# A change to a kernel

A Trainium2 kernel in Tile. Each change is traced through the code before it is run; then its result is given, and at the end why.

## The inputs

From the reference program:

~~~python
D_MODEL = 1024
BATCH = 1
SEQ = 1024
DEPTH = 1
CHUNK = 64
Q_BLOCK = 128
A_HEADS = 8
A_HEAD_DIM = 64
A_WIDTH = A_HEADS * A_HEAD_DIM
IDX_HEADS = 4
IDX_DIM = 64
TOPK_MAX = 256
REL_BUCKETS = 32
REL_MAX_DIST = 128
SSM_GROUPS = 16
SSM_GROUP_CH = 16
SSM_WIDTH = SSM_GROUPS * SSM_GROUP_CH
SSM_STATE = 64
DT_MIN = 0.001
DT_MAX = 0.1
MEM_TOKENS = 256
MEM_HEADS = 4
MEM_HEAD_DIM = 64
MEM_WIDTH = MEM_HEADS * MEM_HEAD_DIM
N_BRANCHES = 3
FFN_DIM = 2816
NORM_EPS = 1e-6
IN_SPLITS = (A_WIDTH, A_HEAD_DIM, A_HEAD_DIM, IDX_HEADS * IDX_DIM, IDX_DIM, IDX_HEADS,
             SSM_WIDTH, MEM_WIDTH, N_BRANCHES * D_MODEL)
W_IN_COLS = (A_WIDTH + 2 * A_HEAD_DIM + IDX_HEADS * IDX_DIM + IDX_DIM + IDX_HEADS
             + SSM_WIDTH + MEM_WIDTH + N_BRANCHES * D_MODEL)
kernel_name = 'hybrid_dsa_s5_memory_macaron_block'
~~~

The reference program's inputs, by name, type and shape:

~~~text
x: float32 [1, 1024, 1024]
mem: float32 [1, 256, 1024]
ffn1_norm: float32 [1, 1024]
ffn1_w_in: float32 [1, 1024, 5632]
ffn1_w_out: float32 [1, 2816, 1024]
mix_norm: float32 [1, 1024]
w_in: float32 [1, 1024, 4548]
a_q_gain: float32 [1, 64]
a_k_gain: float32 [1, 64]
rel_bias: float32 [32, 8]
w_o_a: float32 [1, 512, 1024]
ssm_lambda_re: float32 [1, 16, 64]
ssm_lambda_im: float32 [1, 16, 64]
ssm_log_dt: float32 [1, 16]
ssm_b_re: float32 [1, 16, 64, 16]
ssm_b_im: float32 [1, 16, 64, 16]
ssm_c_re: float32 [1, 16, 16, 64]
ssm_c_im: float32 [1, 16, 16, 64]
ssm_d: float32 [1, 256]
w_glu: float32 [1, 256, 2048]
mem_norm: float32 [1, 1024]
w_mem_kv: float32 [1, 1024, 512]
m_q_gain: float32 [1, 64]
m_k_gain: float32 [1, 64]
w_o_m: float32 [1, 256, 1024]
w_out: float32 [1, 1024, 1024]
ffn2_norm: float32 [1, 1024]
ffn2_w_in: float32 [1, 1024, 5632]
ffn2_w_out: float32 [1, 2816, 1024]
final_norm: float32 [1, 1024]
~~~

## The kernel

This version passes the check below. Parts that the changes do not touch are left out, as marked.

~~~python
from contextlib import ExitStack, contextmanager
import concourse.bass as bass
import concourse.tile as tile
from concourse import mybir
from concourse._compat import with_exitstack
F32 = mybir.dt.float32
F16 = mybir.dt.float16
BF = mybir.dt.bfloat16
I32 = mybir.dt.int32
AF = mybir.ActivationFunctionType
OP = mybir.AluOpType
AX = mybir.AxisListType
PSUM = bass.MemoryType.PSUM
DRAM = bass.MemoryType.DRAM
P = 128
S = 1024
# ... lines 17 to 20 left out
NF = FFN // P
# ... lines 22 to 42 left out
class Engine:
    def __init__(self, model, name, engine):
        self.model, self.name, self.engine = model, name, engine
    def __getattr__(self, op):
        f = getattr(self.engine, op)
        def emit(*a, **k):
            r = f(*a, **k)
            self.model.count(self.name, op, [x for x in list(a) + list(k.values()) if isinstance(x, bass.AP)],
# ... lines 51 to 53 left out
class Model:
# ... lines 55 to 63 left out
    def tile(self, t, bufs):
        ring = self.slots.setdefault(t.tensor.slot_key(), [])
        ring.append(t.tensor.name)
        if len(ring) > bufs:
            self.ring[t.tensor.name] = self.last.get(ring[-bufs - 1], 0.0)
        return t
    def grains(self, ap):
# ... lines 71 to 73 left out
        size, row = mybir.dt.size(ap.dtype), ap.ap[0][0]
        lo = (ap.offset % row if row else ap.offset) * size
        hi = lo + sum((c - 1) * st for st, c in list(ap.ap)[1:]) * size
# ... lines 77 to 94 left out
        at = max([self.t[e]] + [self.ring.get(a.tensor.name, 0.0) for a in outs])
# ... lines 96 to 174 left out
class WBlock:
# ... lines 176 to 178 left out
        self.stage, self.at = 0, 0.0
    def rows_ready(self):
        return all(g.rows is None or g.rows.done for g in self.segs)
# ... lines 182 to 192 left out
    def sumsq(self):
        kb, nc = self.kb, self.kb.nc
        for g in self.segs:
            g.ss = kb.small.tile([P, 3], F32, name="wss", tag="wss", bufs=8)
            if g.rows is not None:
                g.rq = kb.small.tile([P, g.nk], F32, name="wrq", tag="wrq", bufs=4)
                for k in range(g.nk):
                    nc.scalar.activation(kb.junk(g.cols), g.w[:, k], AF.Square, accum_out=g.rq[:, k:k + 1])
                g.nss = 1
            else:
                g.nss = 0
                for c0 in range(0, g.n, S):
                    c1 = min(g.n, c0 + S)
                    nc.scalar.activation(kb.junk(c1 - c0), g.f[:, c0:c1], AF.Square, accum_out=g.ss[:, g.nss:g.nss + 1])
# ... lines 207 to 279 left out
class Rows:
# ... lines 281 to 285 left out
    def put(self, k, src, view=lambda a: a):
# ... lines 287 to 289 left out
        nc.scalar.activation(view(kb.junk(S)), src, AF.Square, accum_out=t[:, 0:1])
# ... lines 291 to 298 left out
class Builder:
# ... lines 300 to 325 left out
    def psum(self, name, mm, ms, lg=0, ao=0):
        with self.tc.tile_pool(name=name, bufs=1, space=PSUM) as self.ps:
            self.n_ps = {"mm": mm, "ms": ms, "lg": lg, "ao": ao}
            yield self.ps
    def bank(self, tag, dt=F32):
        n = self.n_ps[tag]
        return self.nc.tile(self.ps.tile([P, 2048 // mybir.dt.size(dt)], dt, name=tag, tag=tag, bufs=n), n)
    def mm(self):
        return self.bank("mm")
    def ms(self):
        return self.bank("ms")
# ... lines 337 to 353 left out
    def exp(self, out, x, pool, tag):
        nc = self.nc
        sh = list(x.shape)
        t = [pool.tile(sh, F32, name=f"ex{i}", tag=f"ex{i}{tag}") for i in range(3)]
# ... lines 358 to 379 left out
    def load_gains(self, gains):
# ... lines 381 to 383 left out
        for i, g in enumerate(gains):
            nc.sync.dma_start(rows[i * ND:(i + 1) * ND], g.rearrange("o (k p) -> (o k) p", p=P))
        pt = self.ms()
# ... lines 387 to 390 left out
        for i in range(n):
            nc.scalar.activation(self.junk(ND), self.gcol[:, i], AF.Square, scale=32.0, accum_out=ss[:, i:i + 1])
        pt = self.ms()
# ... lines 394 to 402 left out
    def head_gains(self, gq, gk, name):
        nc = self.nc
        r = self.small.tile([P, 2, 64], F32, name="hgr", tag="hgr", bufs=2)
        for i, g in enumerate((gq, gk)):
            nc.scalar.dma_start(r[:, i], g.to_broadcast([P, 64]))
        row = self.const.tile([P, 64], F32, name=name)
# ... lines 409 to 420 left out
    def load_x(self, x, xa, xd, pool):
# ... lines 422 to 428 left out
        for half in range(2):
            v = self.small.tile([P, 4], F32, name="nv", tag="nv", bufs=2)
            y = self.small.tile([P, 4], F32, name="ny", tag="ny", bufs=2)
            for i in range(4):
                nc.scalar.activation(self.junk(D), xt[4 * half + i], AF.Square, accum_out=v[:, i:i + 1])
# ... lines 434 to 442 left out
            for k in range(ND):
                pt = self.bank("lg")
# ... lines 445 to 457 left out
    def rstd_row(self, ss, n_out):
        nc = self.nc
        n = HT // P
        pt = self.ms()
# ... lines 462 to 468 left out
        pr = self.bank("lg")
# ... lines 470 to 490 left out
    def square_add(self, ss, x, first):
        nc = self.nc
        if first:
            nc.scalar.activation(sp(ss), x, AF.Square)
        else:
            sq = self.t2("sq")
            nc.scalar.activation(sp(sq), x, AF.Square)
            nc.vector.tensor_tensor(ss, ss, sq, op=OP.add)
    def matmul3(self, out, w, x, nk, swap=False, ks=None):
        nc = self.nc
        for k in range(nk) if ks is None else ks:
            for i, (a, b) in enumerate(((0, 0), (1, 0), (0, 1)) if swap else ((0, 0), (0, 1), (1, 0))):
# ... lines 503 to 516 left out
    def ffn_in(self, name, pool, a, rows, xa, before=None):
# ... lines 518 to 520 left out
        for i, (f, half) in enumerate(self.head_order(NF)):
# ... lines 522 to 543 left out
    def out_stage(self, blocks, rows, new_xo, xd_in, per, m, done):
# ... lines 545 to 551 left out
        for i, (d, half) in enumerate(order):
# ... lines 553 to 565 left out
            yield from done(d, half, acc, w, xo.pop((d, half)), (k1 - k0) * 0.648)
# ... lines 567 to 576 left out
    def bias_strip(self, rel_bias, pool):
# ... lines 578 to 580 left out
        row = pool.tile([8, 384], F32, name="rbrow")
# ... lines 582 to 587 left out
        pt = self.ms()
# ... lines 589 to 601 left out
        for h in range(0, 8, 2):
# ... lines 603 to 605 left out
            nc.scalar.activation(o, pt, AF.Copy, scale=self.ca[:, 0:1])
# ... lines 607 to 610 left out
        pt = self.ms()
# ... lines 612 to 614 left out
    def key_parts(self, pool, k, n, out, scale=None):
# ... lines 616 to 625 left out
        for j in range(2):
            pt = self.bank("ms", F16)
            for i in range(n):
                nc.tensor.transpose(pt[:, i * P:(i + 1) * P], kh[:, i, j].rearrange("p a d -> p (a d)"), self.ident_h)
            o = out(j)
            src = pt[:, 0:n * P]
            if len(o.shape) > 2:
                src = src.rearrange("p (i h n) -> p i h n", i=2, h=n // 2)
            nc.scalar.activation(o, src, AF.Copy)
            yield None
    def mem_kv(self, pool, mem, w):
        nc = self.nc
        t = pool.tile([P, 2, D], F32, name="mt")
        nc.gpsimd.dma_start(t, mem.rearrange("(i p) d -> p i d", p=P))
        wt = [pool.tile([P, ND, 256], F32, name="mw"), t.rearrange("p i d -> p (i d)").rearrange("p (k c) -> p k c", k=ND)]
        nc.gpsimd.dma_start(wt[0], w[:, 0:256].rearrange("(k p) c -> p k c", p=P))
        ss = self.small.tile([P, 2], F32, name="mss", bufs=1)
        y = self.small.tile([P, 2], F32, name="msy", bufs=1)
        yield "dep"
        for i in range(2):
            nc.scalar.activation(self.junk(D), t[:, i], AF.Square, accum_out=ss[:, i:i + 1])
        nc.vector.tensor_scalar(ss, ss, 1.0 / D, EPS, op0=OP.mult, op1=OP.add)
        self.rsqrt(y, ss, "m")
        for i in range(2):
            nc.vector.tensor_scalar(t[:, i], t[:, i], y[:, i:i + 1], None, op0=OP.mult)
        yield "dep"
        mT = pool.tile([P, ND, 256], F32, name="mT")
        for k in range(0, ND, 2):
            pt = self.ms()
            for j in range(2):
                for i in range(2):
                    nc.tensor.transpose(pt[:, (2 * j + i) * P:(2 * j + i + 1) * P],
                                        t[:, i, (k + j) * P:(k + j + 1) * P], self.ident)
            for j in range(2):
                nc.scalar.activation(mT[:, k + j], pt[:, j * 256:(j + 1) * 256], AF.Copy,
                                     scale=self.gcol[:, 4, k + j:k + j + 1])
            yield None
        nc.gpsimd.dma_start(wt[1], w[:, 256:512].rearrange("(k p) c -> p k c", p=P))
        yield "dep"
        kt = pool.tile([P, 2, 4, 64], F32, name="mkt")
        mk = pool.tile([P, 2, 4, 2, P], F16, name="mkp")
        mv = pool.tile([P, 2, 256], F32, name="mvp")
        self.mk = self.dram.tile([P, 2, 4, 2, P], F16, name="mk")
        self.mv = self.dram.tile([P, 2, 256], F32, name="mv")
        for j in range(2):
            for i in range(2):
                pt = self.ms()
                for k in range(ND):
                    nc.tensor.matmul(pt[:, 0:256], mT[:, k, i * P:(i + 1) * P], wt[j][:, k], start=k == 0, stop=k == ND - 1)
                o = kt[:, i].rearrange("p h d -> p (h d)") if j == 0 else mv[:, i]
                nc.scalar.activation(o, pt[:, 0:256], AF.Copy)
                yield None
            if j == 0:
                sq = pool.tile([P, 8, 64], F32, name="msq")
                k8 = kt.rearrange("p i h d -> p (i h) d")
                self.head_norm(k8, 8, sq)
                nc.vector.tensor_tensor(k8, k8, self.ggm[:, None, :].to_broadcast([P, 8, 64]), op=OP.mult)
                yield "dep"
                yield from self.key_parts(pool, k8, 8, lambda p: mk[:, p].rearrange("p h i n -> p i h n"))
                nc.gpsimd.dma_start(self.mk, mk)
        nc.gpsimd.dma_start(self.mv, mv)
        sv = self.small.tile([P, 1], F32, name="msv", bufs=1)
        nc.scalar.activation(self.junk(HT), mv.rearrange("p i c -> p (i c)"), AF.Square, accum_out=sv)
        yield "dep"
        self.cross_pow2(sv, 1, self.mvs)
        nc.vector.tensor_scalar(self.mvs[:, 2:3], self.mvs[:, 0:1], INV_MUL, None, op0=OP.mult)
        yield None
    def s5_load(self, pool, lam_re, lam_im, log_dt, b_re, b_im, c_re, c_im, d):
        nc = self.nc
        NQ, C = 8, 16
        tile_ = lambda n, sh: pool.tile(sh, F32, name="p" + n)
        rows, ldt, d_t = tile_("rows", [16, P]), tile_("ldt", [8, 2]), tile_("d", [16, 16])
        bs = [tile_(f"b{i}", [P, NQ, C]) for i in range(2)]
        cs_in = [tile_(f"ci{i}", [P, P]) for i in range(2)]
        nc.gpsimd.dma_start(rows[0:8], lam_re.rearrange("(q r) p -> q (r p)", r=2))
        nc.gpsimd.dma_start(rows[8:16], lam_im.rearrange("(q r) p -> q (r p)", r=2))
        nc.gpsimd.dma_start(ldt, log_dt.rearrange("(q r) -> q r", r=2))
        for i, (b, c) in enumerate(((b_re, c_re), (b_im, c_im))):
            nc.gpsimd.dma_start(bs[i], b.rearrange("(q r) p c -> (r p) q c", r=2))
            for r in range(2):
                nc.gpsimd.dma_start(cs_in[i][:, r * 64:(r + 1) * 64], c.rearrange("(q r) c p -> r q c p", r=2)[r])
        nc.gpsimd.dma_start(d_t, d.rearrange("(g c) -> g c", c=16))
        self.s5_in = rows, ldt, bs, cs_in, d_t
    def s5_params(self, pool):
# ... lines 710 to 722 stand in the diff
        nc.vector.tensor_copy(dt8, dte[:, :, None].to_broadcast([8, 2, 64]))
        yield "dep"
        pt = self.ms()
        nc.tensor.transpose(pt[:, 0:16], rows, self.ident[:16, :16])
        nc.tensor.transpose(pt[:, 16:24], dt8.rearrange("q r p -> q (r p)"), self.ident[:8, :8])
        lam = tile_("lam", [P, 3, NQ])
        nc.vector.tensor_copy(lam.rearrange("p a q -> p (a q)"), pt[:, 0:24])
        lr, li, dt = lam[:, 0], lam[:, 1], lam[:, 2]
        pt = self.ms()
        for i in range(2):
            nc.tensor.transpose(pt[:, i * P:(i + 1) * P], cs_in[i], self.ident)
        nc.tensor.transpose(pt[0:16, 2 * P:2 * P + 16], d_t, self.ident[:16, :16])
        cs = [tile_(f"c{i}", [P, NQ, C]) for i in range(2)]
        for i in range(2):
            nc.vector.tensor_copy(cs[i].rearrange("p q c -> p (q c)"), pt[:, i * P:(i + 1) * P])
        dT = tile_("dT", [16, 16])
        nc.vector.tensor_copy(dT, pt[0:16, 2 * P:2 * P + 16])
        yield "dve"
        s8 = lambda n: tile_(n, [P, NQ])
        x, mag, th, k = s8("x"), s8("mag"), s8("th"), s8("k")
        self.mul(x, lr, dt)
        self.exp(mag, x, pool, "b")
        self.mul(th, li, dt)
        nc.vector.tensor_scalar(k, th, 0.15915494309189535, MAGIC, op0=OP.mult, op1=OP.add)
        nc.vector.tensor_scalar(k, k, -MAGIC, None, op0=OP.add)
        for c in TWO_PI:
            nc.vector.scalar_tensor_tensor(th, k, -c, th, op0=OP.mult, op1=OP.add)
        nc.vector.tensor_scalar(th, th, -PI, PI, op0=OP.max, op1=OP.min)
        yield "dve"
        E = tile_("e", [P, 2, NQ])
        cth, sth = E[:, 0], E[:, 1]
        nc.scalar.activation(sth, th, AF.Sin)
        nc.scalar.activation(cth, th, AF.Sin, scale=0.5)
        self.mul(cth, cth, cth)
        nc.vector.tensor_scalar(cth, cth, -2.0, 1.0, op0=OP.mult, op1=OP.add)
        PW = tile_("pw", [P, L + 1, 2, NQ])
        nc.vector.memset(PW[:, 0, 0], 1.0)
        nc.vector.memset(PW[:, 0, 1], 0.0)
        self.mul(PW[:, 1, 0], mag, cth)
        self.mul(PW[:, 1, 1], mag, sth)
        t = tile_("t8", [P, 4, NQ])
        for n in (1, 2, 4):
            w = [PW[:, n:n + 1, j].to_broadcast([P, n, NQ]) for j in range(2)]
            a = [PW[:, 1:n + 1, j] for j in range(2)]
            self.cmul([PW[:, n + 1:2 * n + 1, j] for j in range(2)], w, a, t[:, 0:n])
        yield "dve"
        den, a1, f0, f1, u = s8("den"), s8("a1"), s8("f0"), s8("f1"), s8("u")
        self.mul(den, lr, lr)
        self.mul(u, li, li)
        nc.vector.tensor_tensor(den, den, u, op=OP.add)
        nc.vector.reciprocal(den, den)
        ar, ai = PW[:, 1, 0], PW[:, 1, 1]
        nc.vector.tensor_scalar(a1, ar, -1.0, None, op0=OP.add)
        self.mul(f0, a1, lr)
        self.mul(u, ai, li)
        nc.vector.tensor_tensor(f0, f0, u, op=OP.add)
        self.mul(f0, f0, den)
        self.mul(f1, ai, lr)
        self.mul(u, a1, li)
        nc.vector.tensor_tensor(f1, f1, u, op=OP.subtract)
        self.mul(f1, f1, den)
        bb = [tile_(f"bb{i}", [P, NQ, C]) for i in range(2)]
        big = [tile_(f"big{i}", [P, NQ, P]) for i in range(2)]
        tb = tile_("bigt", [P, NQ, P])
        bc = lambda a: a[:, :, None].to_broadcast([P, NQ, C])
        self.cmul(bb, [bc(f0), bc(f1)], bs, tb[:, :, 0:C])
        yield "dve"
        v = lambda a, n: a[:, :, n * C:(n + 1) * C]
        for n in range(L):
            w = [bc(PW[:, n, j]) for j in range(2)]
            self.cmul([v(b, n) for b in big], w, bb, v(tb, n))
            yield "dve"
        cn = tile_("cn", [P, NQ, C])
        nc.vector.tensor_scalar(cn, cs[1], -1.0, None, op0=OP.mult)
        yield "dep"
        for q in range(0, NQ, 2):
            pt = self.ms()
            for j in range(2):
                for i in range(2):
# ... lines 802 to 808 stand in the diff
        for r in range(2):
            rs = slice(r * 64, (r + 1) * 64)
            pt = self.ms()
            for q in range(NQ):
                o = pt[:, q * C:(q + 1) * C]
                nc.tensor.matmul(o, big[0][rs, q], cs[0][rs, q], start=True, stop=False)
                nc.tensor.matmul(o, big[1][rs, q], cn[rs, q], start=False, stop=True)
            nc.vector.tensor_copy(mr[:, r], pt[:, 0:P].rearrange("p (q c) -> p q c", c=C))
        dd = tile_("dd", [16, 16, C])
        nc.vector.tensor_tensor(dd, self.ident[:16, None, :16].to_broadcast([16, 16, C]),
# ... lines 819 to 825 stand in the diff
            self.cmul([v(b, n) for b in big], w, cs, v(tb, n))
# ... lines 827 to 833 stand in the diff
            self.mul(u, e[0], e[0])
            self.mul(u2, e[1], e[1])
            nc.vector.tensor_tensor(u, u, u2, op=OP.add)
            nc.vector.tensor_scalar(u, u, -0.5, 1.5, op0=OP.mult, op1=OP.add)
            self.mul(e[0], e[0], u)
            self.mul(e[1], e[1], u)
        e = [cth, sth]
        sq = [s8("sq0"), s8("sq1")]
        for i in range(3):
            self.mul(mag, mag, mag)
        for i in range(3):
            self.cmul(sq, e, e, u)
            unit(sq)
            e, sq = sq, e
        yield "dve"
        tab = [tile_(f"tab{i}", [P, NQ, P]) for i in range(2)]
        nc.vector.memset(tab[0][:, :, 0:1], 1.0)
        nc.vector.memset(tab[1][:, :, 0:1], 0.0)
        n = 1
        while n < P:
            w = [a[:, :, None].to_broadcast([P, NQ, n]) for a in e]
            self.cmul([a[:, :, n:2 * n] for a in tab], w, [a[:, :, 0:n] for a in tab], tb[:, :, 0:n])
            n *= 2
            if n < P:
                self.cmul(sq, e, e, u)
                unit(sq)
                e, sq = sq, e
            yield "dve"
        big0 = big[0]
        self.mul(tb, tab[0], tab[0])
        self.mul(big0, tab[1], tab[1])
        nc.vector.tensor_tensor(tb, tb, big0, op=OP.add)
        nc.vector.tensor_scalar(tb, tb, -0.5, 1.5, op0=OP.mult, op1=OP.add)
# ... lines 867 to 876 stand in the diff
        nc.scalar.activation(sq, x, AF.Square)
        v = self.small.tile([P, n], F32, name="hv", tag="hv", bufs=2)
        y = self.small.tile([P, n], F32, name="hy", tag="hy", bufs=2)
        nc.vector.tensor_reduce(v, sq, axis=AX.X, op=OP.add)
        nc.vector.tensor_scalar(v, v, 1.0 / 64, EPS, op0=OP.mult, op1=OP.add)
        self.rsqrt(y, v, "h")
        nc.vector.tensor_tensor(x, x, y[:, :, None].to_broadcast([P, n, 64]), op=OP.mult)
    def query_turn(self, xh, out):
        nc = self.nc
        for i0 in range(0, xh.shape[1], 8):
            pt = self.bank("ms", F16)
            for i in range(8):
                nc.tensor.transpose(pt[:, i * P:(i + 1) * P], xh[:, i0 + i].rearrange("p a d -> p (a d)"), self.ident_h)
            nc.scalar.activation(out(i0), pt.rearrange("p (t h n) -> p t h n", t=2, h=4), AF.Copy)
            yield None
    def tok_unit(self, w, n, tok):
        self.stream.begin(w)
        o = self.mm()
        for k0 in range(0, ND, 4):
            self.matmul3(o[:, 0:n], tok, lambda i, k: w.hl[:, i, k, 0:n], ND, swap=True, ks=range(k0, k0 + 4))
            if k0 == 0:
                yield None
        self.stream.end(w)
        return o
    def feat_unit(self, w, c0, hv, half):
        self.stream.begin(w)
        o = self.mm()
        for k0 in range(0, ND, 4):
            self.matmul3(o, lambda i, k: w.hl[:, i, k, c0:c0 + P], lambda i, k: hv[:, k, i, half * HT:(half + 1) * HT], ND,
                         ks=range(k0, k0 + 4))
            if k0 == 0:
                yield None
        self.stream.end(w)
        return o
    def idx_main(self, w, hv):
        nc = self.nc
        for half in range(2):
            yield f"h2.{half}"
            xh = self.hp.tile([P, 16, 2, 64], F16, name="xh", tag="xh", bufs=2)
            self.qh[half] = xh
            for i in range(4):
                t = 4 * half + i
                o = yield from self.tok_unit(w, 324, lambda j, k: hv[:, k, j, t * P:(t + 1) * P])
                ss = self.small.tile([P, 3], F32, name="qss", tag="qss", bufs=2)
                nc.scalar.activation(self.junk(256), o[:, 0:256], AF.Square, accum_out=ss[:, 0:1])
                self.pow2(ss[:, 0:1], ss[:, 1:2], ss[:, 2:3])
                nc.vector.tensor_scalar(self.wi[:, 1, t], ss[:, 1:2].to_broadcast([P, 4]), INV_MUL / 16, w.inv,
                                        op0=OP.mult, op1=OP.mult)
                x = xh[:, 4 * i:4 * i + 4]
                ov = o[:, 0:256].rearrange("p (h d) -> p h d", h=4)
                nc.scalar.activation(x[:, :, 0], ov, AF.Copy, scale=ss[:, 2:3])
                nc.vector.scalar_tensor_tensor(x[:, :, 1], ov, ss[:, 2:3], x[:, :, 0], op0=OP.mult, op1=OP.subtract)
                nc.scalar.activation(self.kf[:, t], o[:, 256:320], AF.Copy)
                nc.scalar.activation(self.junk(64), o[:, 256:320], AF.Square, accum_out=self.kss[:, t:t + 1])
                nc.scalar.activation(self.wi[:, 0, t], o[:, 320:324], AF.Copy, scale=w.inv)
                if t % 2:
                    self.sched.fire(f"qi{t // 2}")
                if t == 7:
                    self.sched.fire("ki")
                yield None
    def idx_side(self, pool, w):
        nc = self.nc
        qT = pool.tile([P, 8, 4, P], F16, name="qiT")
        kT = pool.tile([P, 2, S], F16, name="kiT")
        for j in range(4):
            yield f"qi{j}"
            x = self.qh[j // 2][:, 8 * (j % 2):8 * (j % 2) + 8]
            yield from self.query_turn(x, lambda i: qT[:, 2 * j:2 * j + 2])
        self.sched.fire("qt")
        yield "ki"
        sc = self.small.tile([P, 3], F32, name="ksc", bufs=1)
        self.cross_pow2(self.kss, 8, sc)
        nc.vector.tensor_scalar(sc[:, 2:3], sc[:, 0:1], INV_MUL, w.inv, op0=OP.mult, op1=OP.mult)
        nc.vector.scalar_tensor_tensor(self.wi[:, 0], self.wi[:, 0], sc[:, 2:3], self.wi[:, 1], op0=OP.mult, op1=OP.mult)
        yield "dep"
        yield from self.key_parts(pool, self.kf, 8, lambda p: kT[:, p], scale=sc[:, 1:2])
        yield "dep"
        for b in TOPK_ORDER:
            W = P * (b + 1)
            wk = self.wk[b]
            for c0 in range(0, W, HT):
                c1 = min(W, c0 + HT)
                n = c1 - c0
                for h in range(4):
                    pt = self.bank("lg")
# ... lines 962 to 976 left out
    def bit_step(self, thr, k, up, d):
# ... lines 978 to 984 left out
        old = self.bit30.to_broadcast(list(thr.shape)) if k is None else thr
        nc.vector.tensor_tensor(thr, old, d, op=OP.bitwise_xor)
    def topk_act(self):
# ... lines 988 to 993 left out
        for i, b in enumerate(blocks):
# ... lines 995 to 997 left out
        for k in [None] + list(range(30, -1, -1)):
            for i, b in enumerate(blocks):
# ... lines 1000 to 1010 left out
        nc.vector.tensor_copy(lo, d)
        nc.vector.tensor_scalar(e, hi, 32768.0, 2.0, op0=OP.is_ge, op1=OP.mult)
        nc.vector.scalar_tensor_tensor(lo, lo, -1.0, e, op0=OP.add, op1=OP.add)
        nc.vector.tensor_scalar(e, lo, 0.0, None, op0=OP.is_lt)
        nc.vector.scalar_tensor_tensor(e, lo, 65536.0, e, op0=OP.is_ge, op1=OP.subtract)
        nc.vector.tensor_tensor(hi, hi, e, op=OP.add)
        nc.vector.scalar_tensor_tensor(lo, e, -65536.0, lo, op0=OP.mult, op1=OP.add)
        nc.vector.tensor_copy(d, hi)
        nc.vector.tensor_scalar(d, d, 16, None, op0=OP.logical_shift_left)
        nc.vector.tensor_copy(low, lo)
        nc.vector.tensor_tensor(low, low, d, op=OP.bitwise_or)
        yield "dve"
        for i, b in enumerate(blocks):
            nc.vector.tensor_scalar(self.pick[:, 0:P * (b + 1)], self.wk[b], tf[:, i:i + 1], 0.0, op0=OP.is_ge, op1=OP.add,
                                    accum_out=acc[:, i:i + 1])
            yield "dve"
        nc.vector.tensor_scalar(d, acc, float(TOPK), -1.0, op0=OP.is_ge, op1=OP.mult)
        nc.vector.tensor_tensor(thr, thr, low, op=OP.bitwise_xor)
        nc.vector.tensor_tensor(thr, thr, d, op=OP.bitwise_and)
        nc.vector.tensor_tensor(thr, thr, low, op=OP.bitwise_xor)
        for i, b in enumerate(blocks):
            yield from self.topk_mask(b, tf[:, i:i + 1])
    def topk_dve(self):
        nc = self.nc
        thr, cnt, u, d = {}, {}, {}, {}
        for b in TOPK_DVE:
            thr[b], d[b] = (self.mx.tile([P, 1], I32, name=f"k{x}{b}") for x in "td")
            cnt[b], u[b] = (self.mx.tile([P, 1], F32, name=f"k{x}{b}") for x in "cu")
            nc.vector.memset(thr[b].bitcast(F32), 0.0)
        def count(b, k):
            nc.vector.tensor_scalar(self.pick[:, 0:P * (b + 1)], self.wk[b], thr[b].bitcast(F32), 0.0,
                                    op0=OP.is_ge if k is None else OP.is_gt, op1=OP.add, accum_out=cnt[b])
        def move(b, k):
            nc.vector.tensor_scalar(u[b], cnt[b], float(TOPK), None, op0=OP.is_ge)
            self.bit_step(thr[b], k, u[b], d[b])
        last = None
        for k in [None] + list(range(30, -1, -1)):
            for b in TOPK_DVE:
                if k is None:
                    yield f"score{b}"
                count(b, k)
                if last is not None:
                    move(*last)
                last = b, k
                yield "dve"
        move(*last)
        for b in TOPK_DVE:
            yield from self.topk_mask(b, thr[b].bitcast(F32))
    def topk_mask(self, b, t):
        nc = self.nc
        W = P * (b + 1)
        x, eq, rank = self.wk[b], self.pick[:, 0:W], self.rank[:, 0:W]
        n = self.small.tile([P, 1], F32, name="ngt", tag="ngt", bufs=2)
        nc.vector.tensor_scalar(eq, x, t, 0.0, op0=OP.is_gt, op1=OP.add, accum_out=n)
        yield "dve"
        nc.vector.tensor_scalar(eq, x, t, None, op0=OP.is_equal)
        nc.vector.tensor_scalar(n, n, -1.0, float(TOPK), op0=OP.mult, op1=OP.add)
        yield "dve"
        nc.vector.tensor_tensor_scan(rank, eq, eq, 0.0, op0=OP.add, op1=OP.max)
        yield "dve"
        nc.vector.scalar_tensor_tensor(eq, rank, n, eq, op0=OP.is_le, op1=OP.mult)
        yield "dve"
        nc.vector.scalar_tensor_tensor(eq, x, t, eq, op0=OP.is_gt, op1=OP.add)
        yield "dve"
        self.masks[b] = x.bitcast(BF)[:, 0:W]
        nc.vector.tensor_scalar(self.masks[b], eq, 0.0, NEG, op0=OP.is_equal, op1=OP.mult)
        self.sched.fire(f"mask{b}")
        yield "dve"
    def s5_main(self, w, hv):
        nc = self.nc
        h5 = hv.rearrange("p k j (n s) -> p k j s n", s=8)
        for j in range(8):
            o = yield from self.tok_unit(w, 256, lambda i, k: h5[:, k, i, j])
            nc.scalar.activation(self.us[:, :, 7 - j], o[:, 0:256].rearrange("p (g c) -> p g c", c=16), AF.Copy,
                                 scale=w.inv)
            if j == 7:
                self.sched.fire("u")
            yield None
    def s5_side(self, pool, rows):
        nc = self.nc
# ... lines 1091 to 1105 stand in the diff
            for f in range(2):
                e4 = 2 * e + f
# ... lines 1108 to 1119 stand in the diff
                    nc.tensor.transpose(pt[:, g * P:(g + 1) * P], us[:, g].rearrange("p j c -> p (j c)"), self.ident)
                nc.scalar.activation(ut.rearrange("p g n -> p (g n)"), pt, AF.Copy)
                yield "dep"
                W = self.bank("lg").rearrange("p (i q n) -> p i q n", i=2, q=2)
                for q in range(2):
                    for i in range(2):
                        for r in range(2):
                            rs = slice(r * 64, r * 64 + 64)
                            nc.tensor.matmul(W[rs, i, q], bat[:, q, i, rs], ut[:, 2 * q + r], start=True, stop=True)
                v = [t4("v0", 2, P), t4("v1", 2, P)]
                z = t4("z", 2, 2, P)
                z = [z[:, 0], z[:, 1]]
                tt = t4("tt", 2, P)
                W = [W[:, 0], W[:, 1]]
                tbl = [tb[:, :, 0], tb[:, :, 1]]
# ... lines 1135 to 1164 stand in the diff
            yv = yt.rearrange("p (n s) -> p s n", s=8)
            for i0 in range(0, 8, 4):
                pt = self.ms()
                for i in range(4):
                    for f in range(2):
                        ys = self.us[:, 8 * e + 4 * f:8 * e + 4 * f + 4].rearrange("p g j c -> p (g j c)")
                        nc.tensor.matmul(pt[64 * f:64 * f + 64, i * P:(i + 1) * P], ys[:, (i0 + i) * 64:(i0 + i + 1) * 64],
                                         self.ident, start=True, stop=True)
                nc.scalar.activation(yv[:, i0:i0 + 4], pt.rearrange("p (s n) -> p s n", s=4), AF.Copy)
                yield None
            rows.put(e, yt)
            yield None
        self.sched.fire("y")
    def heads_main(self, w, hv, nh, name, v=None):
        nc = self.nc
        for half in range(2):
            self.hq.append((name, half))
            if nh > 1 and len([a for a in self.hq if a[0] != "kv"]) > 2:
                a = [a for a in self.hq if a[0] != "kv"][-3]
                yield "n{}.{}".format(*a)
            x = self.hp.tile([P, 4 * nh, 64], F32, name="hx", tag=f"hx{nh}", bufs=2)
            self.hx[name, half] = x
            for i in range(4):
                t = 4 * half + i
                o = yield from self.tok_unit(w, P if v is not None else 256, lambda j, k: hv[:, k, j, t * P:(t + 1) * P])
                nc.scalar.activation(x[:, i * nh:(i + 1) * nh].rearrange("p h d -> p (h d)"), o[:, 0:nh * 64],
                                     AF.Copy, scale=w.inv)
                if v is not None:
                    nc.scalar.activation(v[:, t], o[:, 64:P], AF.Copy, scale=w.inv)
                    nc.scalar.activation(self.junk(64), v[:, t], AF.Square, accum_out=self.vss[:, t:t + 1])
                if i == 3:
                    self.sched.fire(f"{name}.{half}")
                yield None
    def heads_side(self, kT, outs):
        nc = self.nc
        for half in range(2):
            yield f"kv.{half}"
            x = self.hx.pop(("kv", half))
            self.head_norm(x, 4, self.hp.tile([P, 4, 64], F32, name="ksq", tag="ksq"))
            nc.vector.tensor_tensor(x, x, self.gga[:, None, :].to_broadcast([P, 4, 64]), op=OP.mult)
            yield "dep"
            yield from self.key_parts(self.hp, x, 4, lambda p: kT[:, p, half * HT:(half + 1) * HT])
        self.cross_pow2(self.vss, 8, self.vs)
        nc.vector.tensor_scalar(self.vs[:, 2:3], self.vs[:, 0:1], INV_MUL, None, op0=OP.mult)
        self.sched.fire("kv")
        yield "qt"
        for name, out in outs:
            for half in range(2):
                yield f"{name}.{half}"
                x = self.hx.pop((name, half))
                xh = self.hp.tile([P, 16, 2, 64], F16, name="xh", tag="xh", bufs=2)
                self.head_norm(x, 16, xh.rearrange("p n j d -> p (n j d)").bitcast(F32).rearrange("p (n d) -> p n d", d=64))
                yield "dep"
                nc.scalar.activation(xh[:, :, 0], x, AF.Copy)
                nc.vector.tensor_tensor(xh[:, :, 1], x, xh[:, :, 0], op=OP.subtract)
                self.sched.fire(f"n{name}.{half}")
                yield "dep"
                yield from self.query_turn(xh, lambda i: out(half, i // 4))
            self.sched.fire(name)
            yield None
    def out_parts(self, pool, o, nh, z, scale):
        nc = self.nc
        nc.vector.reciprocal(z, z)
        nc.vector.tensor_scalar(z, z, scale, None, op0=OP.mult)
        on = self.t2("on")[:, 0:nh * 64].rearrange("p (h d) -> p h d", h=nh)
        oh = pool.tile([P, 2, nh, 64], F16, name="oh", tag="oh")
        nc.vector.tensor_tensor(on, o.rearrange("p (h d) -> p h d", h=nh), z[:, :, None].to_broadcast([P, nh, 64]),
                                op=OP.mult)
        nc.scalar.activation(oh[:, 0], on, AF.Copy)
        nc.vector.tensor_tensor(oh[:, 1], on, oh[:, 0], op=OP.subtract)
        return oh
    def out_turn(self, oh, dst):
        nc = self.nc
        n = oh.shape[2]
        pt = self.bank("ms", F16)
        for j in range(n // 2):
            for i in range(2):
                nc.tensor.transpose(pt[:, (2 * j + i) * P:(2 * j + i + 1) * P],
                                    oh[:, i, 2 * j:2 * j + 2].rearrange("p h d -> p (h d)"), self.ident_h)
        nc.scalar.activation(dst.rearrange("p a n -> p (a n)"), pt[:, 0:n * P], AF.Copy)
    def mem_attention(self, pool, qT):
# ... lines 1246 to 1252 left out
        def logits(t):
            sm = self.small.tile([P, 2, 4], F32, name="msm", tag="msm", bufs=4)
            pe = pool.tile([P, 4, 256], F32, name="mp", tag="mp", bufs=2)
            for j in range(2):
                lg = self.bank("lg")
                for r in range(2):
                    h = 2 * j + r
                    for p in range(2):
                        nc.tensor.matmul(lg[:, r * 256:(r + 1) * 256], qT[:, t, h],
                                         mk[:, p, h].rearrange("p i n -> p (i n)"), start=p == 0, stop=p == 1)
                hs = slice(2 * j, 2 * j + 2)
                nc.vector.tensor_reduce(sm[:, 0, hs], lg.rearrange("p (r n) -> p r n", r=2), axis=AX.X, op=OP.max)
                nc.vector.tensor_scalar(sm[:, 0, hs], sm[:, 0, hs], self.cm[:, 2:3], None, op0=OP.mult)
                for r in range(2):
                    h = 2 * j + r
                    nc.scalar.activation(pe[:, h], lg[:, r * 256:(r + 1) * 256], AF.Exp, bias=sm[:, 0, h:h + 1],
# ... lines 1269 to 1281 left out
        def mix(t):
            pT, sm = st[t]
            o = self.bank("ao")[:, 0:256]
# ... lines 1285 to 1290 left out
        for i in range(n + 3):
# ... lines 1292 to 1300 left out
            if i >= 3:
                self.out_turn(st.pop(i - 3), qT[:, i - 3])
        self.sched.fire("om")
        yield None
    def attention(self, pool, qT, kT, v):
# ... lines 1306 to 1312 left out
        def logits(b, h):
# ... lines 1314 to 1325 left out
            for pieces in banks:
                lg = self.bank("lg")
                lgs.append(lg)
                for c0, c1, k0 in pieces:
                    o, m = lg[:, c0 % HT:c0 % HT + c1 - c0], c1 - c0
# ... lines 1331 to 1338 left out
            for j, (c0, c1) in enumerate(((256, min(512, W)), (512, W))):
# ... lines 1340 to 1344 left out
            if W > 256:
                c = 2 if W > 512 else 1
                nc.vector.tensor_scalar(sm[:, 3:4], sm[:, 0:1], sm[:, c:c + 1], self.ca[:, 2:3], op0=OP.max, op1=OP.mult)
            else:
                nc.vector.tensor_scalar(sm[:, 3:4], sm[:, 0:1], self.ca[:, 2:3], None, op0=OP.mult)
            nc.scalar.activation(pe[:, 0:W], pe[:, 0:W], AF.Exp, bias=sm[:, 3:4], scale=self.ca[:, 1:2],
# ... lines 1351 to 1363 left out
        def mix(b, h):
            pT = st.pop((b, h))
            if h == 0:
                st["o"] = self.bank("ao")
# ... lines 1368 to 1370 left out
            if h == 7:
                z = zs.pop(b)
                st["oh"] = b, self.out_parts(pool, o, 8, z, self.vs[:, 1:2])
        n = len(todo)
        for i in range(n + 3):
# ... lines 1376 to 1384 left out
            if "oh" in st:
                b, oh = st.pop("oh")
# ... lines 1387 to 1394 left out
    def mixer_blocks(self, w_in, w_glu, w_o_a, w_o_m, w_out, gi):
        base = self.ginv[:, gi:gi + 1]
        col = lambda c0, c1, uses, mul=1.0: WBlock(self, [Seg([(0, w_in[:, c0:c1])], ND, c1 - c0, mul=mul, base=base)], uses)
        w = dict(qi=WBlock(self, [Seg([(0, w_in[:, 640:964])], ND, 324, base=base)], 8),
# ... lines 1399 to 1416 left out
    def mixer(self, w, xa, ss, xd_in, xd_out):
# ... lines 1418 to 1439 left out
        def side():
            with tc.tile_pool(name="ix", bufs=1) as pool:
                self.kf = pool.tile([P, 8, 64], F32, name="kf")
                yield from self.idx_side(pool, w["qi"])
            with tc.tile_pool(name="ma", bufs=1) as pool:
# ... lines 1445 to 1447 left out
            with tc.tile_pool(name="s5", bufs=1) as pool:
# ... lines 1449 to 1454 left out
            with tc.tile_pool(name="at", bufs=1) as pool:
# ... lines 1456 to 1490 left out
        for d in range(ND):
# ... lines 1492 to 1500 left out
            for half in range(2):
# ... lines 1502 to 1509 left out
                if d < 4:
                    t1, t2 = tl.pop(2 * d + half)
# ... lines 1512 to 1550 left out
        for n in range(2 * ND):
# ... lines 1552 to 1559 left out
            t0, mt = ml.pop((d, half)), ml[d]
# ... lines 1561 to 1570 left out
    def final(self, xa, ss, gb, out):
# ... lines 1572 to 1574 left out
        def turn(d, half, xn):
            pt = self.bank("lg")
# ... lines 1577 to 1591 left out
        def done(d, half, acc, w, xo, pe):
            if late:
                turn(*late.pop())
# ... lines 1595 to 1599 left out
        def rest():
            turn(*late.pop())
        return done, rest
@with_exitstack
def tile_hybrid_block(ctx, tc, x, mem, ffn1_norm, ffn1_w_in, ffn1_w_out, mix_norm, w_in, a_q_gain, a_k_gain, rel_bias,
# ... lines 1605 to 1621 left out
    kb.gga, kb.ca = kb.head_gains(a_q_gain, a_k_gain, "ga")
    kb.ggm, kb.cm = kb.head_gains(m_q_gain, m_k_gain, "gm")
    g1, g2 = Rows(kb, NF, "G"), Rows(kb, NF, "H")
    a1, b1 = kb.ffn_blocks(ffn1_w_in[0], ffn1_w_out[0], 0, g1)
# ... lines 1626 to 1629 left out
    pa = st.enter_context(tc.tile_pool(name="g1", bufs=1))
    g1.pool = pa
    def setup():
        with tc.tile_pool(name="ld", bufs=1) as pool:
            yield from kb.load_x(x[0], xa, xd[0], pool)
        with tc.tile_pool(name="si", bufs=1) as pool:
            kb.s5_load(pool, ssm_lambda_re[0], ssm_lambda_im[0], ssm_log_dt[0], ssm_b_re[0], ssm_b_im[0], ssm_c_re[0],
                       ssm_c_im[0], ssm_d[0])
            with tc.tile_pool(name="sv", bufs=1) as pool:
                yield from kb.mem_kv(pool, mem[0], w_mem_kv[0])
            with tc.tile_pool(name="su", bufs=1) as pool:
                yield from kb.bias_strip(rel_bias, pool)
            with tc.tile_pool(name="sw", bufs=1) as pool:
# ... lines 1643 to 1645 left out
    def before(f):
        if f == 12 and g1.pool is pa:
            yield "setup"
            g1.pool = st.enter_context(tc.tile_pool(name="g2", bufs=1))
    def main():
        yield from kb.ffn_in("1", pa, a1, g1, xa, before)
# ... lines 1652 to 1654 left out
        yield from kb.out_stage(b1, g1, xo, xd[0], 1, 2, kb.keep_x("2", xa, ss, xd[1]))
        st.close()
        yield from kb.mixer(mw, xa, ss, xd[1], xd[2])
        with tc.tile_pool(name="g3", bufs=1) as pool:
# ... lines 1659 to 1674 left out
def kernel(**inputs):
# ... lines 1676 to 1686 left out
    for i, (shape, dtype) in enumerate(_OUTS):
# ... lines 1688 to 1694 left out
~~~

## The check

Each version is built for the chip and then run in the instruction-level simulator with its race detector on. The run must end, and the outputs must be finite and agree with the reference within bounds. A version can fail by a data race, a semaphore race, a deadlock, NaN or inf, wrong values, a read of memory that it has not written, or a refusal by the build. The simulator fills memory that was never written with NaN and refuses most reads of bytes that still belong to an earlier tile. Tile gives a tile its slot at its first write; tiles of one tag take their slots in the order in which the code first writes them, while other ready work may be reordered; a deadlock over slots is found when the kernel is built. The race detector takes semaphore waits and drains, with what follows from them, as order. Queue order serves between TensorE's matmuls and transposes, except in the row-tile case below; on another engine it does not order a compute instruction's write after an earlier compute instruction's read, whatever the distance. It also counts as data races, when nothing orders them, two engines on one PSUM bank and 32-partition quadrant, reads included; two matmuls from different row tiles of one tiling mode into one bank and quadrant; and two Pool instructions in which different Q7 cores both read or both write the same 16 partitions, the cores being counted from each operand's start partition. A wait on an engine's compute instruction covers its earlier compute instructions. Most reads of SBUF or PSUM bytes last written under another tensor's name are refused, padding included.

## Change 1, to the kernel above

~~~diff
--- before.py
+++ after.py
@@ -710,13 +710,16 @@
         nc = self.nc
         NQ, L, C = 8, 8, 16
         dr = lambda n, sh: self.dram.tile(sh, F32, name="s5" + n)
-        self.s5 = dict(bat=dr("bat", [P, NQ, 2, P]), ca=dr("ca", [P, NQ, 2, P]), tb=dr("tb", [P, NQ, 2, P]),
-                       cf=dr("cf", [P, NQ, P]), m=dr("m", [16, 16, 15, 16]))
+        self.s5 = dr("t", [P, 4, 18 * P])
+        part = lambda i0, n: self.s5[:, :, i0 * P:(i0 + n) * P]
+        four = lambda i0: part(i0, 4).rearrange("p e (q i n) -> p e q i n", q=2, i=2)
+        bat_d, tb_d, ca_d, cf_d = four(0), four(4), four(14), part(8, 2).rearrange("p e (q n) -> p e q n", q=2)
+        m_d = dr("m", [16, 16, 15, 16])
         tile_ = lambda n, sh, dt=F32: pool.tile(sh, dt, name="p" + n, tag="p" + n)
         rows, ldt, bs, cs_in, d_t = self.s5_in
         zero = tile_("zero", [P, 480])
         nc.gpsimd.memset(zero, 0.0)
-        nc.gpsimd.dma_start(self.s5["m"].rearrange("g c k d -> (g c k d)").rearrange("(p n) -> p n", p=P), zero)
+        nc.gpsimd.dma_start(m_d.rearrange("g c k d -> (g c k d)").rearrange("(p n) -> p n", p=P), zero)
         dte = tile_("dte", [8, 2])
         self.exp(dte, ldt, pool, "a")
         dt8 = tile_("dt8", [8, 2, 64])
@@ -802,7 +805,7 @@
                     nc.tensor.transpose(pt[:, (2 * j + i) * P:(2 * j + i + 1) * P], big[i][:, q + j], self.ident)
             o = self.t2("bo")
             nc.scalar.activation(o, pt, AF.Copy)
-            nc.gpsimd.dma_start(self.s5["bat"][:, q:q + 2].rearrange("p q i n -> p (q i n)"), o)
+            nc.gpsimd.dma_start(bat_d[:, q // 2].rearrange("p q i n -> p (q i n)"), o)
             yield None
         m = tile_("m", [P, 16, C])
         mr = m.rearrange("p (q r) c -> p r q c", r=2)
@@ -819,7 +822,7 @@
                                 dT[:, :, None].to_broadcast([16, 16, C]), op=OP.mult)
         nc.vector.tensor_tensor(m[:16], m[:16], dd, op=OP.add)
         for kk in range(L):
-            nc.gpsimd.dma_start(self.s5["m"][:, :, 7 + kk, :].rearrange("g c d -> c g d"), m[kk * C:(kk + 1) * C])
+            nc.gpsimd.dma_start(m_d[:, :, 7 + kk, :].rearrange("g c d -> c g d"), m[kk * C:(kk + 1) * C])
         yield "dve"
         for n in range(L):
             w = [bc(PW[:, n + 1, j]) for j in range(2)]
@@ -827,7 +830,7 @@
             yield "dve"
         nc.vector.tensor_scalar(big[1], big[1], -1.0, None, op0=OP.mult)
         for i in range(2):
-            nc.gpsimd.dma_start(self.s5["ca"][:, :, i], big[i])
+            nc.gpsimd.dma_start(ca_d[:, :, :, i], big[i].rearrange("p (e q) n -> p e q n", q=2))
         yield "dve"
         u2 = s8("u2")
         def unit(e):
@@ -867,10 +870,15 @@
         yield "dve"
         for i in range(2):
             self.mul(tab[i], tab[i], tb)
-            nc.gpsimd.dma_start(self.s5["tb"][:, :, i], tab[i])
+            nc.gpsimd.dma_start(tb_d[:, :, :, i], tab[i].rearrange("p (e q) n -> p e q n", q=2))
         nc.vector.tensor_copy(big0, mag[:, :, None].to_broadcast([P, NQ, P]))
         nc.vector.memset(big0[:, :, 0:1], 0.0)
-        nc.gpsimd.dma_start(self.s5["cf"], big0)
+        nc.gpsimd.dma_start(cf_d, big0.rearrange("p (e q) n -> p e q n", q=2))
+        t_d = part(10, 4).rearrange("p e (g n) -> p e g n", g=4)
+        for k in range(L):
+            for e in range(4):
+                nc.gpsimd.dma_start(t_d[k * C:(k + 1) * C, e],
+                                    m_d[4 * e:4 * e + 4, :, k:k + L, :].rearrange("g c k d -> c g (k d)"))
         yield "dve"
     def head_norm(self, x, n, sq):
         nc = self.nc
@@ -1091,15 +1099,8 @@
         t4 = lambda n, *sh: pool.tile([P] + list(sh), F32, name=n, tag=n)
         tabs = {}
         def fetch(e4):
-            t5 = lambda n, *sh: pool.tile([P] + list(sh), F32, name=n, tag=n, bufs=2)
-            bat, tb, cf, T = tabs[e4] = t5("bat", 2, 2, P), t5("tb", 2, 2, P), t5("cf", 2, P), t5("T", 4, P)
-            qs = slice(2 * e4, 2 * e4 + 2)
-            nc.gpsimd.dma_start(bat, self.s5["bat"][:, qs])
-            nc.gpsimd.dma_start(tb, self.s5["tb"][:, qs])
-            nc.gpsimd.dma_start(cf, self.s5["cf"][:, qs])
-            for k in range(8):
-                nc.gpsimd.dma_start(T[k * 16:(k + 1) * 16],
-                                    self.s5["m"][4 * e4:4 * e4 + 4, :, k:k + 8, :].rearrange("g c k d -> c g (k d)"))
+            t = tabs[e4] = pool.tile([P, 18 * P], F32, name="tabs", tag="tabs", bufs=2)
+            nc.gpsimd.dma_start(t, self.s5[:, e4])
         fetch(0)
         yield "u"
         for e in range(2):
@@ -1108,12 +1109,10 @@
                 us = self.us[:, 4 * e4:4 * e4 + 4]
                 if e4 < 3:
                     fetch(e4 + 1)
-                bat, tb, cf, T = tabs.pop(e4)
-                ca = t4("ca", 2, 2, 2, P)
-                nc.gpsimd.memset(ca, 0.0)
-                for r in range(2):
-                    rs = slice(r * 64, r * 64 + 64)
-                    nc.gpsimd.dma_start(ca[rs, :, :, r], self.s5["ca"][rs, 2 * e4:2 * e4 + 2])
+                t = tabs.pop(e4)
+                four = lambda i0: t[:, i0 * P:(i0 + 4) * P].rearrange("p (q i n) -> p q i n", q=2, i=2)
+                bat, tb, ca = four(0), four(4), four(14)
+                cf, T = t[:, 8 * P:10 * P], t[:, 10 * P:14 * P].rearrange("p (g n) -> p g n", g=4)
                 ut = t4("ut", 4, P)
                 pt = self.ms()
                 for g in range(4):
@@ -1135,30 +1134,34 @@
                 self.cmul(v, W, tbl, tt, conj=True)
                 fl = lambda a: a.rearrange("p q n -> p (q n)")
                 for i in range(2):
-                    nc.vector.tensor_tensor_scan(fl(z[i]), fl(cf), fl(v[i]), 0.0, op0=OP.mult, op1=OP.add)
+                    nc.vector.tensor_tensor_scan(fl(z[i]), cf, fl(v[i]), 0.0, op0=OP.mult, op1=OP.add)
                 yield "dve"
                 for i in range(2):
                     nc.vector.memset(v[i][:, :, 0:1], 0.0)
                 sh = lambda a: [b[:, :, 0:P - 1] for b in a]
                 self.cmul([a[:, :, 1:P] for a in v], sh(z), sh(tbl), tt[:, :, 0:P - 1])
                 yield "dep"
-                pt = self.bank("lg")
-                for q in range(2):
-                    for r in range(2):
-                        nc.tensor.matmul(pt[:, (2 * q + r) * P:(2 * q + r + 1) * P], ut[:, 2 * q + r], T[:, 2 * q + r],
-                                         start=q == 0 and r == 0, stop=False)
-                for q in range(2):
-                    for i in range(2):
-                        nc.tensor.matmul(pt[:, 2 * q * P:(2 * q + 2) * P], v[i][:, q],
-                                         ca[:, q, i].rearrange("p r n -> p (r n)"), start=False, stop=q == 1 and i == 1)
+                pts = [self.bank(n)[:, 0:2 * P].rearrange("p (q n) -> p q n", q=2) for n in ("lg", "ao")]
+                for r, pt in enumerate(pts):
+                    for q in range(2):
+                        nc.tensor.matmul(pt[:, q], ut[:, 2 * q + r], T[:, 2 * q + r], start=q == 0, stop=False)
+                for r, pt in enumerate(pts):
+                    rs = slice(r * 64, r * 64 + 64)
+                    for q in range(2):
+                        for i in range(2):
+                            nc.tensor.matmul(pt[:, q], v[i][rs, q], ca[rs, q, i], start=False, stop=q == 1 and i == 1)
                 g1 = t4("z", 2, 2, P).rearrange("p i q n -> p (i q n)")
-                nc.scalar.activation(g1, pt, AF.Square)
+                gr = g1.rearrange("p (q r n) -> p r q n", q=2, r=2)
+                for r, pt in enumerate(pts):
+                    nc.scalar.activation(gr[:, r], pt, AF.Square)
                 nc.vector.tensor_scalar(g1, g1, GELU_A, 1.0, op0=OP.mult, op1=OP.add)
-                nc.vector.tensor_tensor(g1, g1, pt, op=OP.mult)
+                for r, pt in enumerate(pts):
+                    nc.vector.tensor_tensor(gr[:, r], gr[:, r], pt, op=OP.mult)
                 nc.scalar.activation(g1, g1, AF.Tanh, scale=GELU_B)
                 ys = us.rearrange("p g j c -> p (g j c)").rearrange("p (i g c) -> p g i c", i=8, g=4)
                 v4 = lambda a: a.rearrange("p (g i c) -> p g i c", g=4, i=8)
-                nc.vector.scalar_tensor_tensor(g1, g1, 1.0, pt, op0=OP.add, op1=OP.mult)
+                for r, pt in enumerate(pts):
+                    nc.vector.scalar_tensor_tensor(gr[:, r], gr[:, r], 1.0, pt, op0=OP.add, op1=OP.mult)
                 nc.scalar.activation(ys, v4(g1), AF.Copy)
                 yield "dep"
             yt = t4("yt", S)
~~~

### Trace

1. The diff, hunk by hunk.
- Hunk 1: four DRAM tables merge into `self.s5`, shape [128, 4, 2304]; views `bat_d`, `tb_d`, `cf_d`, `ca_d`; `m` becomes `m_d`.
- Hunk 2: the `bat` store goes to `bat_d[:, q // 2]`.
- Hunk 3: the `m` stores use `m_d`.
- Hunks 4 and 5: `ca`, `tb`, `cf` stores go to the views; 32 new DRAM-to-DRAM DMAs `m_d` to `t_d` on the GpSimd queue.
- Hunk 6: `fetch` is one DMA into tag `tabs`, bufs=2.
- Hunk 7: tables become slices of `t`; the zero-padded `ca` tile, its memset and two DMAs go.
- Hunk 8: scan operand `cf`; the output spreads over an `lg` and an `ao` bank; K=64 matmuls; GELU steps split by `r`.

2. Is every byte of `self.s5[:, e4]` written before `fetch` reads it? In units of 128 columns: `bat` 0-4, `tb` 4-8, `cf` 8-10, `T` 10-14, `ca` 14-18. That covers 18 with no overlap, and the reader uses the same offsets (`four(0), four(4), four(14)`, `t[:, 8 * P:10 * P]`, `t[:, 10 * P:14 * P]`). `bat_d[:, q // 2]` for q = 0, 2, 4, 6 fills e = 0..3, 512 columns each. `ca_d` and `tb_d` with i = 0, 1 fill all e and q. `t_d[k * C:(k + 1) * C, e]` runs from partitions 0:16 (k=0) through 64:80 (k=4) to 112:128 (k=7), for each e. No hole remains.

3. Do the indices keep their meaning? `"p (e q) n -> p e q n", q=2` maps old index `2 * e4 + q` to (e4, q), which is the old `qs` slice. The `t_d` source expression is the old `T` fetch with `e` for `e4`; k=7 reads `7:15` of 15, in bounds. Shapes agree: [16, 4, 128] on both sides. On the SBUF side dim 0 stays the partition, and `(e q)` splits only the free dim. The `ca_d` destination has four dims, [128, 4, 2, 128], in runs of 512 bytes, 1024 descriptors per DMA. The Trainium skill does not say what number of dims a GpSimd DMA accepts, so a refusal here cannot be excluded or derived.

4. Are the DRAM accesses ordered? `m_d` is written by the zero DMA, then by eight `7 + kk` stores, then read by the 32 new DMAs; `self.s5` is written by those and read by `fetch`. The Trainium skill, "DMA: Bandwidth & Descriptors", states that a shared queue does not order two DMAs and that only the completion semaphore does. Both tensors come from `self.dram.tile`, so Tile records the write-then-read edges and emits those waits. The two `ca_d` stores (i = 0, 1) name disjoint bytes. `big0` is overwritten after the `ca` store reads it, an edge on a pool tile that Tile also tracks. This suspicion is closed by the tile dependencies.

5. Can tag `tabs` deadlock, or overflow? `fetch(0)` takes slot 0, trip e4=0 issues `fetch(1)` into slot 1. Trip 1 issues `fetch(2)`, which needs slot 0; the last readers of table 0 are trip 0's matmuls, written earlier in the code. Trip 2 fetches table 3 into slot 1, trip 3 fetches nothing. Space: old 2 × (2048 + 2048 + 1024 + 2048) + 4096 = 18432 bytes; new 2 × 9216 = 18432. The total is unchanged.

6. What goes with the removed block? The Pool memset and the `ca[rs, :, :, r]` DMAs carried only waits on the old `ca` slot and its DRAM source. Their readers, the matmuls, now wait on the `tabs` DMA instead.

7. Are the values the same? Old: `v[i][:, q]` (K=128) against block-diagonal `ca`, so column block r received only rows `rs`. New: `v[i][rs, q]` against `ca[rs, q, i]`, both [64, 128], both starting at partition 0 for r=0 and 64 for r=1. The sum is identical. Old `pt` was laid out (q r n); `gr[:, r]` is [128, 2, 128] at columns (2q + r) × 128 of `g1`, matching `pts[r]` as (q n). `cf` is [128, 256], equal to the old `fl(cf)`.

8. Do the written-bits hold? Per bank: q=0 `ut`·`T` with `start=True` clears the bank's bits and writes columns 0:128; q=1 with `start=False` finds bits clear and overwrites 128:256. The Trainium skill, "PSUM — Partial Sum Buffer", gives this idiom: one start flag per bank, disjoint columns. The four K=64 matmuls per bank then add. All outputs span 128 partitions. Columns 256:512 are never read.

9. Is there a row-tile collision? TensorE order per trip: `lg` full ×2, `ao` full ×2, `lg` rows 0:64 ×4, `ao` rows 64:128 ×4. Tile (0) writes only `lg`, tile (64) only `ao`, because `pts` is indexed by the same `r` as `rs`. The check counts different row tiles of one tiling mode; a K=128 matmul and a K=64 matmul on one bank are of different modes, and the PSUM page says matmuls complete in program order. The Tile page's wording "except across row tiles" leaves a small doubt for full-row followed by tile (64) on `ao`. Slot reuse: the next writer of either slot waits for the readers, which follow the matmuls. The `W` bank uses column tiles with K=128.

10. Do ScalarE and VectorE meet on one bank? Square reads `lg`, then `ao`. `tensor_scalar(g1, g1, ...)` reads all of `g1`, so it waits for both Squares, and the VectorE PSUM reads follow through `gr`. No later ScalarE instruction reads `pts`; Tanh and Copy read `g1` only. Each VectorE instruction has one PSUM input, and `scalar_tensor_tensor` now takes [128, 2, 128] patterns with two free dims. `gr[:, 0]` and `gr[:, 1]` are disjoint. The new `g1` takes the `z` slot after `sh(z)` is read.

11. Is the `ao` bank available? `bank` needs `self.n_ps["ao"]` above 0. The `psum(...)` call for this phase is left out. In `side()`, pools "ma", "s5", "at" run in sequence, and the printed `ao` users are `mem_attention` before and `attention` after, so the tag is in use on both sides. `mem_attention` finishes its `out_parts` reads before `s5_side` starts. With a single slot, trip e4+1 waits for trip e4's `scalar_tensor_tensor`, which depends on nothing later. `lg` use stays at two tiles a trip, `W` then `pts[0]`. No cycle forms.

12. Weighing. No step led to a certain fault. Possible ones, in order of meeting: a build refusal of a four-dim or DRAM-to-DRAM DMA (step 3), then a race report on the `ao` bank (step 9). The riskiest new access is the K=64 matmul from partitions 64:128, and `pts = [self.bank(n)... for n in ("lg", "ao")]` closes it by giving each row tile its own bank. The forecast is that the version passes.

Verdict before the run: it passes the check (chance of passing: 77 in 100).

### Result

The version passed the check.

## Why change 1 passed

A near version failed with a data race:

~~~text
PsumBankConflict: PSUM bank conflict (core 0): PE WRITE(lg_10268) and the earlier PE WRITE(lg_10268) both use PSUM bank 3, partitions 0-31, and nothing orders them: the earlier instruction is PE instruction #10671 and engine PE is only synchronized with PE instructions through #10593. PSUM collision: two Tensor Engine matmuls from different row tiles (stationary operands at SBUF partitions 0 and 64, tiling mode 64x128) write the same PSUM bank quadrant (partitions 0-127 and 0-127) without ordering. The PE array runs different row tiles of one tiling mode concurrently; on trn2 this is NRT error 1004 (PSUM_COLLISION) at 4 or more fp32 columns per matmul and silently wrong sums at 1-2 columns.
[cut]
~~~

From that version to this one:

~~~diff
--- before.py
+++ after.py
@@ -1142,23 +1142,25 @@
                 self.cmul([a[:, :, 1:P] for a in v], sh(z), sh(tbl), tt[:, :, 0:P - 1])
                 yield "dep"
-                pt = self.bank("lg")
-                for q in range(2):
-                    for r in range(2):
-                        nc.tensor.matmul(pt[:, (2 * q + r) * P:(2 * q + r + 1) * P], ut[:, 2 * q + r], T[:, 2 * q + r],
-                                         start=q == 0 and r == 0, stop=False)
-                for q in range(2):
-                    for r in range(2):
-                        rs = slice(r * 64, r * 64 + 64)
+                pts = [self.bank(n)[:, 0:2 * P].rearrange("p (q n) -> p q n", q=2) for n in ("lg", "ao")]
+                for r, pt in enumerate(pts):
+                    for q in range(2):
+                        nc.tensor.matmul(pt[:, q], ut[:, 2 * q + r], T[:, 2 * q + r], start=q == 0, stop=False)
+                for r, pt in enumerate(pts):
+                    rs = slice(r * 64, r * 64 + 64)
+                    for q in range(2):
                         for i in range(2):
-                            nc.tensor.matmul(pt[:, (2 * q + r) * P:(2 * q + r + 1) * P], v[i][rs, q], ca[rs, q, i],
-                                             start=False, stop=q == 1 and r == 1 and i == 1)
+                            nc.tensor.matmul(pt[:, q], v[i][rs, q], ca[rs, q, i], start=False, stop=q == 1 and i == 1)
                 g1 = t4("z", 2, 2, P).rearrange("p i q n -> p (i q n)")
-                nc.scalar.activation(g1, pt, AF.Square)
+                gr = g1.rearrange("p (q r n) -> p r q n", q=2, r=2)
+                for r, pt in enumerate(pts):
+                    nc.scalar.activation(gr[:, r], pt, AF.Square)
                 nc.vector.tensor_scalar(g1, g1, GELU_A, 1.0, op0=OP.mult, op1=OP.add)
-                nc.vector.tensor_tensor(g1, g1, pt, op=OP.mult)
+                for r, pt in enumerate(pts):
+                    nc.vector.tensor_tensor(gr[:, r], gr[:, r], pt, op=OP.mult)
                 nc.scalar.activation(g1, g1, AF.Tanh, scale=GELU_B)
                 ys = us.rearrange("p g j c -> p (g j c)").rearrange("p (i g c) -> p g i c", i=8, g=4)
                 v4 = lambda a: a.rearrange("p (g i c) -> p g i c", g=4, i=8)
-                nc.vector.scalar_tensor_tensor(g1, g1, 1.0, pt, op0=OP.add, op1=OP.mult)
+                for r, pt in enumerate(pts):
+                    nc.vector.scalar_tensor_tensor(gr[:, r], gr[:, r], 1.0, pt, op0=OP.add, op1=OP.mult)
                 nc.scalar.activation(ys, v4(g1), AF.Copy)
                 yield "dep"
~~~

The riskiest place is the new pair of K=64 matmul groups, `v[i][rs, q]` against `ca[rs, q, i]`, whose stationary operands start at partition 0 for r=0 and at 64 for r=1. The original kernel was safe with a single `lg` bank because its matmuls were K=128 against the zero-padded `ca`, so there were no row tiles.

The deciding rule is in the message and in the Trainium skill, "PSUM — Partial Sum Buffer": different row tiles of one tiling mode run concurrently and must not write one bank and quadrant without ordering, and queue order does not separate them.

The line `pts = [self.bank(n)... for n in ("lg", "ao")]`, with `rs` taken from the same `r` as `pt`, sends row tile 0 only to `lg` and row tile 64 only to `ao`.

The near version kept `pt = self.bank("lg")` for both values of `r`. Its message names two PE writes to `lg_10268` in PSUM bank 3, from stationary operands at partitions 0 and 64 in mode 64x128. The message gives no source line, but an r=0 and an r=1 matmul of that loop match it: no other printed code writes one `lg` tile from K=64 operands at partitions 0 and 64, and the two versions differ only in this bank, the matmuls that write it and its readers. Their columns were disjoint, which does not help. The passing version on a chip: not run.

The trace in hindsight. Step 9 decided it: "Tile (0) writes only `lg`, tile (64) only `ao`". The pass settles three doubts for the build and the simulator only: the four-dim and DRAM-to-DRAM DMAs on the GpSimd queue were accepted (step 3), the K=128 matmuls followed by the rows 64:128 matmuls on `ao` raised no race (step 9), and the `ao` tag had a slot in this phase (step 11). Step 11 rested on the left-out `psum(...)` call and inferred the slot from the other users of `ao`. Step 4 rested on Tile's tracking of DRAM tiles, which the clean race run supports.

To carry over. When a change replaces a zero-padded K=128 matmul by K=64 matmuls whose operands start at partitions 0 and 64, list the PSUM bank that each row tile writes and check that no bank and quadrant receives both without ordering; disjoint columns in one bank are not enough.
